# A change to a kernel

A Trainium2 kernel in raw Bass. Each change is traced through the code before it is run; then its result is given, and at the end why.

## The inputs

From the reference program:

~~~python
D_MODEL = 1024
BATCH = 1
SEQ = 512
DEPTH = 1
N_META = 16
BLOCK = 128
PAD = BLOCK - N_META
WINDOW = 128
A_HEADS = 8
A_KV_HEADS = 2
A_HEAD_DIM = 64
B_HEADS = 8
B_HEAD_DIM = 64
B_Q_RANK = 256
B_KV_RANK = 128
IDX_HEADS = 4
IDX_DIM = 64
TOPK_MAX = 256
N_BUCKETS = 32
MAX_DISTANCE = 128
TOTAL_HEADS = A_HEADS + B_HEADS
D_FF = -(-8 * D_MODEL // (3 * 256)) * 256
EPS = 1e-6
NEG = -1e30
IN_WIDTHS = (A_HEADS * A_HEAD_DIM, A_KV_HEADS * A_HEAD_DIM, A_KV_HEADS * A_HEAD_DIM,
             B_Q_RANK, B_KV_RANK, IDX_HEADS * IDX_DIM, IDX_DIM, IDX_HEADS, 2 * D_MODEL)
IN_SPLITS = tuple(sum(IN_WIDTHS[:i + 1]) for i in range(len(IN_WIDTHS) - 1))
D_IN = sum(IN_WIDTHS)
HEAD_DIM = 64
A_HEADS_2 = D_MODEL // 256
A_V_DIM = 2 * HEAD_DIM
A_WIDTH = A_HEADS_2 * A_V_DIM
B_HEADS_2 = D_MODEL // 128
B_KV_HEADS = max(1, B_HEADS_2 // 4)
B_GROUP = B_HEADS_2 // B_KV_HEADS
B_WIDTH = B_HEADS_2 * HEAD_DIM
D_FF_2 = -(-8 * D_MODEL // (3 * 256)) * 256
VA_W = A_WIDTH
def setup_inputs(seed=0):
    out = dict(first_inputs(seed))
    for name, value in second_inputs(seed + 1).items():
        if name != "x":
            out[name + "_2"] = value
    return out
def setup_inputs(seed=0):
    import zlib
    import numpy as np
    out = dict(_drawn_inputs(seed))
    spreads = {}
    factors = {'b_gates': 8.0,
     'q_norm_g': 8.0,
     'kv_norm_g': 4.826,
     'idx_k_ln_g': 3.27,
     'idx_k_ln_b': 5.704,
     'sinks': 8.0,
     'norm_mix_2': 3.536,
     'lambda_q1_2': 8.0,
     'lambda_k1_2': 3.091,
     'subln_gain_2': 6.679,
     'sink_logits_2': 64.0,
     'norm_ffn_2': 4.061,
     'norm_final_2': 8.052,
     'lambda_q2_2': 8.0,
     'lambda_k2_2': 8.0}
    for name, (base, spread) in spreads.items():
        noise = np.random.default_rng([zlib.crc32(name.encode()), seed]).standard_normal(out[name].shape)
        drawn = base * np.exp(spread * noise) if base else spread * noise
        out[name] = jnp.asarray(drawn.astype(out[name].dtype))
    for name, factor in factors.items():
        out[name] = (out[name] * factor).astype(out[name].dtype)
    return out
~~~

## The kernel

This version passes the check below. Parts that the changes do not touch are left out, as marked.

~~~python
from contextlib import ExitStack
import numpy as np
import concourse.bass as bass
from concourse import mybir
F32 = mybir.dt.float32
F32R = mybir.dt.float32r
BF16 = mybir.dt.bfloat16
I32 = mybir.dt.int32
ACT = mybir.ActivationFunctionType
ALU = mybir.AluOpType
AX_X = mybir.AxisListType.X
P = 128
D = 1024
KD = D // P
# ... lines 15 to 17 left out
META = 16
NKEY = META + SEQ
# ... lines 20 to 24 left out
HD = 64
NH = 8
EPS = 1e-6
# ... lines 28 to 88 left out
ROW = {}
NROWS = 0
for _n, _s in ROWS:
    ROW[_n] = NROWS
# ... lines 93 to 95 left out
class Tally:
    def __init__(self, eng, sem):
        self.eng, self.sem, self.n, self.off = eng, sem, 0, 0
    def link(self, ins):
        ins.then_inc(self.sem, 1)
        self.n += 1
        self.eng.wait_ge(self.sem, self.off + self.n)
# ... lines 103 to 141 left out
GATE_START = {l: [n for n, c in enumerate(q) for _ in range(c)][0::4] for l, q in GATE_QUARTERS.items()}
GATE_DONE = {l: [n for n, c in enumerate(q) for _ in range(c)][3::4] for l, q in GATE_QUARTERS.items()}
assert all(sum(q) == 4 * 2 * KD for q in GATE_QUARTERS.values())
GATE_EARLY = 4
Y_NORM = [8, 10, 12, 14]
def build(nc, t, out):
    with ExitStack() as ctx:
        def sem(name):
            return ctx.enter_context(nc.semaphore(name))
# ... lines 151 to 157 left out
        def keep(name, shape, dt=F32):
            tensor, top[0] = at(name, shape, top[0], dt)
            return tensor
        hT = keep("hT", [P, KD, SEQ])
        stage = keep("stage", [P, 2, NFH * P])
        wh = keep("wh", [P, 2, NFH * P], F32R)
        wl = keep("wl", [P, 2, NFH * P], F32R)
        Rk = keep("Rk", [P, NKEY])
        R = Rk[:, META:NKEY]
        tmp = keep("tmp", [P, 2, SEQ])
        ident = keep("ident", [P, P])
        ones = keep("ones", [P, P])
        gvec = keep("gvec", [P, NROWS])
        bhalf = keep("bhalf", [P, 2 * KD])
        g12 = keep("g12", [P, KD])
        kvg = keep("kvg", [P, P])
        ikg = keep("ikg", [P, 2, HD])
        sinkb = keep("sinkb", [P, 2, NH])
        nsink = keep("nsink", [P, 2, NH])
        tab = keep("tab", [BUCKETS + 1, 2 * NH])
        wuv = keep("wuv", [P, NH * HD])
        wuk = keep("wuk", [P, NH * HD])
        ikz = keep("ikz", [P, 2, NKEY])
        kbm = ikz
# ... lines 182 to 187 stand in the diff
        st = keep("st", [P, 12, NH])
        rst = keep("rst", [P, 16])
        rs = keep("rs", [P, 16])
        lam = keep("lam", [P, 4])
        neglam = keep("neglam", [P, 1])
        subg = keep("subg", [P, 1])
        gate0 = top[0]
        gate = keep("gate", [P, 2 * KD, SEQ])
        xin, o = at("xin", [P, NB, D], gate0)
        metain, o = at("metain", [META, 2, D], o)
        junk, o = at("junk", [P, D], o)
        rows, o = at("rows", [NROWS, P], o)
        lam4, o = at("lam4", [P, 4, HD], o)
        lamj, o = at("lamj", [P, HD], o)
        meta_diag, o = at("meta_diag", [META, 2, META], o)
        assert o <= top[0]
        hn0 = top[0]
        hn = keep("hn", [P, 2, KD, NKEY], F32R)
# ... lines 206 to 218 left out
        squares, _ = at("squares", [P, D], ar0)
# ... lines 220 to 301 left out
        yout, _ = at("yout", [P, NB, D], gate0)
        psL = ctx.enter_context(nc.psum_tensor("psL", [P, 2, 512], F32))
        psS = ctx.enter_context(nc.psum_tensor("psS", [P, 4, 512], F32))
        def x_bank(k):
            return (psL[:, k % 2, :], psS[:, 2 + k % 2, :])[k // 2 % 2]
        def kz_banks(c):
            return psT if c % 2 else psL
        def vB_bank(c):
            return (psL[:, 0, :], psL[:, 1, :], psT[:, 0, :], psT[:, 1, :], psL[:, 0, :])[c]
        psT = ctx.enter_context(nc.psum_tensor("psT", [P, 2, 512], F32))
        def fin_bank(n, half):
            return ((psS[:, 2, :], psS[:, 3, :]), (psL[:, 0, :], psL[:, 1, :]), (psS[:, 0, :], psS[:, 1, :]), (psT[:, 0, :], psS[:, 2, :]))[n][half]
        def last_bank(half, b):
            return (psS if half else psL)[:, b, 0:HT]
        fA_row = nc.dram_tensor("bias_row_A", [NH, LEN_A], F32).ap()
        fB_row = nc.dram_tensor("bias_row_B", [NH, LEN_B], F32).ap()
        fA_dram = nc.dram_tensor("bias_by_distance_A", [P, NH, LEN_A + 1], F32).ap()
        fB_dram = nc.dram_tensor("bias_by_distance_B", [P, NH, LEN_B + 1], F32).ap()
        w_in = [sem(f"w_in{b}") for b in range(2)]
        hi = [sem(f"hi{b}") for b in range(2)]
        lo = [sem(f"lo{b}") for b in range(2)]
        mm = [sem(f"mm{b}") for b in range(2)]
        ev = [sem(f"ev{b}") for b in range(2)]
        x_in = [sem(f"x_in{q}") for q in range(4)]
        dve_own = sem("dve_own")
# ... lines 327 to 334 stand in the diff
        nat_t, nat_taken, nat_ok, key_t, key_taken, bqhi, bqlo = [
            sem(n) for n in "nat_t nat_taken nat_ok key_t key_taken bqhi bqlo".split()]
        kz_mm, kz_even, kz_odd, kz_zero, vB_mm, vB_a, vB_d, cm8_ok, biasM_ok, vm8_ok = [
            sem(n) for n in "kz_mm kz_even kz_odd kz_zero vB_mm vB_a vB_d cm8_ok biasM_ok vm8_ok".split()]
        lg_mm, lg_taken, lg_used = [sem(n) for n in "lg_mm lg_taken lg_used".split()]
        sel_ok, keys_zero = sem("sel_ok"), sem("keys_zero")
        th_ok = [sem(f"th_ok{b}") for b in range(2)]
        ph = {}
        for n in ("w1", "la", "df", "w2"):
            ph[n] = {k: sem(f"{n}_{k}") for k in "s neg p pt ptx pv meta es on".split()}
        oT_mm, o_hi, o_lo = [sem(n) for n in "oT_mm o_hi o_lo".split()]
        mix_ok, mix_hi, mix_lo, t_ok, hid_ok, hid_hi, hid_lo = [
            sem(n) for n in "mix_ok mix_hi mix_lo t_ok hid_ok hid_hi hid_lo".split()]
        h_sq, h_sq2, hg_hi, hg_lo = [sem(n) for n in "h_sq h_sq2 hg_hi hg_lo".split()]
        biasD_ok, biasW_ok, dist_ok, df_sum, y_sq, lam_e = [
            sem(n) for n in "biasD_ok biasW_ok dist_ok df_sum y_sq lam_e".split()]
        recip_ok, kbm_ok = sem("recip_ok"), sem("kbm_ok")
        hg_ok, xt_sum, xt_hi, xt_lo = [sem(n) for n in "hg_ok xt_sum xt_hi xt_lo".split()]
        ws_sum, ws_hi, ws_lo = [sem(n) for n in "ws_sum ws_hi ws_lo".split()]
        acc_x, acc_y, out_x, out_y, out_z, gate_ok = [sem(n) for n in "acc_x acc_y out_x out_y out_z gate_ok".split()]
        fin_gain, fin_rms, fin_out = sem("fin_gain"), sem("fin_rms"), sem("fin_out")
        last_mm, last_add, last_sq, last_sum_ok = sem("last_mm"), sem("last_add"), sem("last_sq"), sem("last_sum_ok")
        fin_t, fin_ok = [sem("fin_t0"), sem("fin_t1")], [sem("fin_ok0"), sem("fin_ok1")]
# ... lines 358 to 363 left out
        def _(sp):
            def load(name, i, b, src, col, piece=0, width=P):
                kc = KC[name]
                slot = stage[:, b, 0:kc * P].rearrange("p (k n) -> p k n", k=kc)
                if piece == 0 and not (name == "kv1" and isinstance(i, int) and i == 0):
# ... lines 369 to 371 left out
            XQ = D // 4
            for q in range(4):
                sp.dma_start(xin[:, :, q * XQ:(q + 1) * XQ], t["x"][0].rearrange("(n p) d -> p n d", p=P)[:, :, q * XQ:(q + 1) * XQ]).then_inc(x_in[q], 16)
                if q == 1:
                    load("kv1", 0, 0, win1, kv_cols[0])
            for name, n in ROWS[1:]:
                src = t[name].rearrange("a (k p) -> (a k) p", p=P) if len(t[name].shape) == 2 else t[name].rearrange("(k p) -> k p", p=P)
                sp.dma_start(rows[ROW[name]:ROW[name] + n, :], src).then_inc(rows_in, 16)
# ... lines 380 to 396 left out
            def layer_rest(l, win, gates_at, wa, wb, wo, wg, wu, wd):
# ... lines 398 to 406 left out
                for part, ab in enumerate("abc"):
# ... lines 408 to 438 left out
                sp.wait_ge(fin_ok[1], by_scalar)
                sp.dma_start(out[0, n * P:(n + 1) * P, :], yout[:, n, :]).then_inc(fin_out, 16)
            sp.wait_ge(fin_out, NB * 16)
        @block.gpsimd
        def _(pool):
            own = Tally(pool, pool_own)
            own.link(pool.memset(ident[:], 0.0))
            own.link(pool.affine_select(out=ident[:], in_=ident[:], compare_op=ALU.not_equal, fill=1.0, base=0,
                                        pattern=[[-1, P]], channel_multiplier=1))
            own.link(pool.memset(mine8[:], 1.0))
            own.link(pool.affine_select(out=mine8[:], in_=mine8[:], compare_op=ALU.is_ge, fill=0.0, base=0,
                                        pattern=[[-META, NH]], channel_multiplier=1))
# ... lines 451 to 457 stand in the diff
            for tile_ in (akz, ikz):
                for g in range(2):
                    pool.memset(tile_[(1 - g) * HD:(2 - g) * HD, g, :], 0.0).then_inc(keys_zero, 1)
                    zeroed += 1
                    pool.wait_ge(keys_zero, zeroed)
            for tile_ in (cn, ikn, avn):
                pool.memset(tile_[:, MC, :], 0.0)
            own.link(pool.memset(causal[:], 0.0))
            pool.affine_select(out=causal[:], in_=causal[:], compare_op=ALU.is_ge, fill=NEG, base=NKEY - P,
                               pattern=[[-1, NKEY]], channel_multiplier=1).then_inc(zeros, 1)
            for q in range(4):
                pool.wait_ge(x_in[q], 16)
            for l, name in enumerate(("sinks", "sink_logits_2")):
# ... lines 471 to 473 left out
            for n, name in enumerate(("idx_k_ln_g", "idx_k_ln_b")):
                pool.dma_start(ikg[:, n, :], bass.AP(tensor=t[name].tensor, offset=0, ap=[[0, P], [1, HD]])).then_inc(vec_in, 16)
            for n, name in enumerate(("lambda_q1_2", "lambda_k1_2", "lambda_q2_2", "lambda_k2_2")):
# ... lines 477 to 536 left out
            pool.memset(m8d[:, :, 4 * META:], 0.0).then_inc(zeros, 1)
# ... lines 538 to 545 left out
            def stack_maps_meta(u):
# ... lines 547 to 550 left out
                pool.tensor_copy(m8d[:, i % 2, h * META:(h + 1) * META], W6[:, u % 3, 0, 0:META]).then_inc(ph["df"]["meta"], 1)
# ... lines 552 to 574 left out
            pool.wait_ge(zeros, 2)
# ... lines 576 to 594 left out
        def _(act):
            act.preload_act_table(ACT.Exp)
            act.dma_start(rows[0:KD, :], t["attn_norm_g"].rearrange("a (k p) -> (a k) p", p=P)).then_inc(g1_in, 16)
            act.dma_start(metain[:, 0, :], t["meta_tokens"]).then_inc(meta_in, 16)
            act.dma_start(metain[:, 1, :], t["meta_tokens_2"]).then_inc(meta_in, 16)
            def high(name, i, b):
                act.wait_ge(w_in[b], 16 * (LOAD0[name] + LOADS[name]) + i * (16 * LOADS[name]))
                if not (name == "kv1" and isinstance(i, int) and i == 0):
                    act.wait_ge(mm[b], PAIR0[name] + i)
                n = KC[name] * P
                act.activation(wh[:, b, 0:n], stage[:, b, 0:n], ACT.Copy).then_inc(hi[b], 1)
# ... lines 606 to 614 left out
                elif PAIRS[name] > 2:
                    with act.Fori(0, PAIRS[name] - 1) as i:
                        high(name, i, 1)
                        high_next(name, i, False)
                high(name, PAIRS[name] - 1, 1)
                high_next(name, PAIRS[name] - 1, True)
            for k in range(KD):
                act.wait_ge(x_t, k + 1)
                if k == 0:
                    act.wait_ge(gvec_ok, 1)
                g = ROW["attn_norm_g"] + k
                act.activation(hn[:, 0, k, META:], x_bank(k), ACT.Copy, scale=gvec[:, g:g + 1])
# ... lines 627 to 637 stand in the diff
                act.activation(junk[:], xin[:, n, :], ACT.Square, accum_out=st[:, 0, n:n + 1]).then_inc(x_sq, 1)
            high("kv1", 1, 0)
            high("kv1", 1, 1)
            high_next("kv1", 1, True)
            act.wait_ge(lam_sum, 1)
            act.activation(lam[:, 2:4], lam[:, 0:2], ACT.Exp).then_inc(lam_e, 1)
            only_high("bq1")
            high("iq1", 0, 1)
            act.wait_ge(ssq_in, 1)
            for k in range(2):
                g = ROW["q_norm_g"] + k
                act.activation(bqg[:, 0, k, :], bqT[:, k, :], ACT.Copy, scale=gvec[:, g:g + 1]).then_inc(bqhi, 1)
# ... lines 650 to 654 left out
            act.activation(cT[:, META:NKEY], psS[:, 0, :], ACT.Copy)
            act.activation(cT[:, 0:META], psT[:, 0, 0:META], ACT.Copy).then_inc(key_taken, 1)
# ... lines 657 to 694 left out
            def softmax_unit(p, u, tile, col):
                act.wait_ge(p["neg"], u + 1)
                act.activation(tile, tile, ACT.Exp, bias=negm[:, col:col + 1], scale=-1.0,
                               accum_out=rsum[:, col:col + 1]).then_inc(p["p"], 1)
            def sink_part(p, l, i):
                act.wait_ge(p["es"], 2 * i + 1)
                act.activation(st[:, 3, :], st[:, 2, :], ACT.Exp).then_inc(p["es"], 1)
            def take_turn(p, n, width, dst):
# ... lines 703 to 705 left out
                act.activation(dst[:, n % 2, 0:width], psT[:, n % 2, 0:width], ACT.Copy).then_inc(p["ptx"], 1)
            def heads_high(m, dst, gain=1.0, before={}):
                for i in range(NB):
# ... lines 709 to 711 left out
                    act.activation(dst[:, 0, :, i * P:(i + 1) * P], psS[:, i, :].rearrange("p (c q) -> p c q", c=4),
                                   ACT.Copy, scale=gain).then_inc(o_hi, 1)
# ... lines 714 to 724 left out
            def odd_keys(c):
                act.wait_ge(kz_mm, c + 1)
                act.activation(as_halves(kz[HD:P, 2 * c + 1, :], NKEY), kz_banks(c)[HD:P, :, 0:NKEY // 2], ACT.Copy).then_inc(kz_odd, 1)
# ... lines 728 to 730 left out
            for c in (1, 3):
                act.wait_ge(vB_mm, c + 1)
                act.activation(vB[:, c, :], vB_bank(c), ACT.Copy).then_inc(vB_a, 1)
# ... lines 734 to 741 left out
            def branches(l):
                name, m0 = f"br{l}", (l - 1) * KD
                def pair(i, last):
# ... lines 745 to 748 left out
                    act.activation(mix[:, 0, bass.ds(i, 1), :], mix32[:, 2, :], ACT.Copy).then_inc(mix_hi, 1)
# ... lines 750 to 753 left out
            def squares_and_gain(name, norm, grow):
                def chunk(i, b):
                    act.wait_ge(ev[b], PAIR0[name] + i + 1)
                    act.wait_ge(h_sq2, 2 * i + (squares_cleared(norm) + b))
                    act.activation(hn[:, 0, bass.ds(2 * i + b, 1), META:], hT[:, bass.ds(2 * i + b, 1), :], ACT.Copy,
                                   scale=gvec[:, bass.ds(2 * i + (grow + b), 1)]).then_inc(hg_hi, 1)
                    act.activation(sq[:], hT[:, bass.ds(2 * i + b, 1), :], ACT.Square).then_inc(h_sq, 1)
                    act.activation(hg[:, bass.ds(2 * i + b, 1), :], hT[:, bass.ds(2 * i + b, 1), :], ACT.Copy,
                                   scale=gvec[:, bass.ds(2 * i + (grow + b), 1)]).then_inc(hg_ok, 1)
# ... lines 763 to 770 left out
            def sum_high(pair, half):
# ... lines 772 to 775 left out
                act.activation(wsh[:, cols], wsum[:, cols], ACT.Copy).then_inc(ws_hi, 1)
            def second_high(name, i):
                act.wait_ge(w_in[1], 16 * (LOAD0[name] + LOADS[name]) + i * (16 * LOADS[name]))
                act.wait_ge(mm[1], PAIR0[name] + i)
                act.activation(wh[:, 1, SEQ:2 * SEQ], stage[:, 1, SEQ:2 * SEQ], ACT.Copy).then_inc(hi[1], 1)
            def token_sum_high(l, n):
                act.wait_ge(xt_sum, 4 * (l - 1) + n + 1)
                act.activation(xt[:, 0, TOKEN_SUMS[n]], (ta, tb)[n % 2][:], ACT.Copy).then_inc(xt_hi, 1)
            def inner_high(i, f0):
                act.wait_ge(hid_ok, f0 + i + 1)
                act.activation(hid[:, 0, i, :], ft[:, 4, :], ACT.Copy).then_inc(hid_hi, 1)
            def swiglu(l, part):
# ... lines 788 to 814 left out
                for i, n in pairs_:
                    last = i == pairs_[-1][0]
                    act.wait_ge(acc_x, 3 * n + 1)
                    act.activation(part_x[:, 0:HT], psS[:, 0, 0:HT], ACT.Copy).then_inc(out_x, 1)
                    high(name, i + 1, 0)
                    act.wait_ge(mm[1], PAIR0[name] + i + 1)
                    act.activation(part_z[:, 0:HT], psS[:, 3, 0:HT], ACT.Copy).then_inc(out_z, 1)
                    act.wait_ge(acc_y, 2 * n + 1)
                    act.activation(part_z[:, HT:], psS[:, 2, 0:HT], ACT.Copy).then_inc(out_y, 1)
                    high(name, i + 1, 1)
                    act.wait_ge(acc_x, 3 * n + 2)
                    act.activation(part_x[:, HT:], psS[:, 0, 0:HT], ACT.Copy).then_inc(out_x, 1)
# ... lines 827 to 846 left out
            def chunk1(i, b):
# ... lines 848 to 850 left out
                act.activation(hn[:, 0, n, META:], hT[:, n, :], ACT.Copy, scale=g12[:, n]).then_inc(hg_hi, 1)
                act.activation(tmp[:, 0, :], hT[:, n, :], ACT.Square)
                act.activation(tmp[:, 1, :], hT[:, n, :], ACT.Square,
                               scale=gvec[:, bass.ds(2 * i + (ROW["final_norm_g"] + b), 1)]).then_inc(h_sq, 1)
# ... lines 855 to 861 left out
            act.activation(hn[:, 0, :, 0:META], metaT[:, 1, :, :], ACT.Copy).then_inc(mhi, 1)
# ... lines 863 to 865 left out
            def middle_meta():
# ... lines 867 to 869 left out
                act.activation(kbm[:, :, NEAR + META:], kbz[:, :, META + NEAR:NKEY], ACT.Copy).then_inc(kbm_ok, 1)
# ... lines 871 to 908 left out
            def chunk2(i, b):
# ... lines 910 to 912 left out
                act.activation(hgf[:, bass.ds(2 * i + b, 1), :], hT[:, bass.ds(2 * i + b, 1), :], ACT.Copy,
                               scale=gvec[:, bass.ds(2 * i + (ROW["norm_final_2"] + b), 1)]).then_inc(fin_gain, 1)
# ... lines 915 to 934 left out
            def last_gain(half, b):
                cols = slice(half * HT, (half + 1) * HT)
                g = ROW["norm_final_2"] + KD - 2 + b
                act.activation(hgf[:, KD - 2 + b, cols], hT[:, KD - 2 + b, cols], ACT.Copy, scale=gvec[:, g:g + 1]).then_inc(fin_gain, 1)
            def rows_out(n, half):
                act.wait_ge(fin_rms, n // 2 + 1)
                act.wait_ge(fin_t[half], n + 1)
                act.activation(yout[:, n, half * SEQ:(half + 1) * SEQ], fin_bank(n, half), ACT.Copy, scale=rs[:, n:n + 1]).then_inc(fin_ok[1], 1)
# ... lines 943 to 955 left out
        def _(v):
            dv = Tally(v, dve_own)
            def spread(ap, width):
                return ap.unsqueeze(2).broadcast_to([ap.shape[0], ap.shape[1], width])
# ... lines 960 to 977 left out
            def rsqrt(x, y, n, parts=P, done=None):
                step = rst[0:parts, 0:n]
                c = 3 / 8
                dv.link(v.tensor_scalar(y.bitcast(I32), x.bitcast(I32), -0.5, RSQRT_SEED, ALU.mult, ALU.add))
                dv.link(v.tensor_tensor(step, y, y, ALU.mult))
                dv.link(v.tensor_tensor(step, step, x, ALU.mult))
                dv.link(v.scalar_tensor_tensor(out=step, in0=step, scalar=-10 / 3, in1=step, op0=ALU.add, op1=ALU.mult))
                dv.link(v.scalar_tensor_tensor(out=y, in0=step, scalar=5.0, in1=y, op0=ALU.add, op1=ALU.mult))
                dv.link(v.scalar_tensor_tensor(out=step, in0=y, scalar=-0.5 * c ** 3, in1=y, op0=ALU.mult, op1=ALU.mult))
                dv.link(v.tensor_tensor(step, step, x, ALU.mult))
                ins = v.scalar_tensor_tensor(out=y, in0=step, scalar=1.5 * c, in1=y, op0=ALU.add, op1=ALU.mult)
                if done:
                    ins.then_inc(done[0], 1)
                    v.wait_ge(*done)
                else:
                    dv.link(ins)
            def diagonals(dst, r):
                for n in range(NB):
                    ins = v.tensor_scalar(dst[:, n, :], ident[:], r[:, n:n + 1], None, ALU.mult)
                return ins
            def x_low(k):
                g = ROW["attn_norm_g"] + k
                v.wait_ge(x_taken, k + 1)
                v.scalar_tensor_tensor(out=hn[:, 1, k, META:], in0=hT[:, k, :], scalar=gvec[:, g:g + 1],
                                       in1=hn[:, 0, k, META:].bitcast(F32), op0=ALU.mult, op1=ALU.subtract).then_inc(xlo, 1)
            v.wait_ge(gvec_t, 1)
            v.tensor_copy(gvec[:, 0:KD], psT[:, 1, 0:KD]).then_inc(gvec_ok, 1)
            v.wait_ge(gvec_ok, 1)
            def meta_low(count):
                v.wait_ge(mhi, count)
# ... lines 1008 to 1051 stand in the diff
                b0 = ROW["b_gates"]
                g = ROW["subln_gain_2"]
                dv.link(v.tensor_scalar(subg[:], gvec[:, g:g + 1], 1.0 - LAMBDA0, None, ALU.mult))
                g1, g2 = ROW["final_norm_g"], ROW["norm_mix_2"]
                dv.link(v.tensor_tensor(g12[:], gvec[:, g1:g1 + KD], gvec[:, g2:g2 + KD], ALU.mult))
                dv.link(v.tensor_scalar(bhalf[:], gvec[:, b0:b0 + 2 * KD], 0.5, None, ALU.mult))
                v.wait_ge(lam_in, 64)
                dv.link(v.tensor_tensor_reduce(out=lamj[:], in0=lam4[:, 0, :], in1=lam4[:, 1, :], scale=1.0, scalar=0.0,
                                               op0=ALU.mult, op1=ALU.add, accum_out=lam[:, 0:1]))
                dv.link(v.tensor_tensor_reduce(out=lamj[:], in0=lam4[:, 2, :], in1=lam4[:, 3, :], scale=1.0, scalar=0.0,
                                               op0=ALU.mult, op1=ALU.add, accum_out=lam[:, 1:2]))
                v.memset(lamj[:, 0:1], 0.0).then_inc(lam_sum, 1)
                v.wait_ge(f_mm, 1)
                v.tensor_copy(fA[:], psL[0:NH, 0, 0:LEN_A]).then_inc(fA_ok, 1)
                v.wait_ge(f_mm, 2)
                v.tensor_copy(fB[:, 0:512], psL[0:NH, 1, :])
                v.tensor_copy(fB[:, 512:LEN_B], psT[0:NH, 0, 0:LEN_B - 512]).then_inc(fA_ok, 1)
            def take_keys(name, i, b, dst):
                done(name, i, b)
                v.tensor_tensor(as_halves(dst, NKEY), psS[:, 2 * b:2 * b + 2, 0:NKEY // 2], as_halves(Rk[:], NKEY), ALU.mult).then_inc(ev[b], 1)
            def take_scaled(name, i, b, dst, by, scale=1.0):
                done(name, i, b)
                v.scalar_tensor_tensor(out=dst, in0=psL[:, b, :], scalar=scale, in1=by, op0=ALU.mult, op1=ALU.mult).then_inc(ev[b], 1)
            def split_keys(name, i, b, dst, again=0):
                done(name, i, b)
                for g in range(2):
# ... lines 1078 to 1084 stand in the diff
            keys = [bkvT[:], ikwT[:], None, avT[:]]
            for i in range(2):
                if i:
                    low("kv1", i, 1)
                if i:
                    split_keys("kv1", i, 0, akz)
                    low_next("kv1", i, True)
                else:
                    take_keys("kv1", i, 0, keys[2 * i])
                take_keys("kv1", i, 1, keys[2 * i + 1])
                if i == 0:
                    start_rest()
# ... lines 1097 to 1109 left out
            v.wait_ge(zeros, 1)
            v.wait_ge(nat_t, 1)
            for n, dst in enumerate((cn, ikn, avn)):
                dv.link(v.tensor_copy(dst[:, 0:NB, :], psS[:, n, :].rearrange("p (c f) -> p c f", c=NB)))
                ins = v.tensor_copy(dst[0:META, MC, :], psT[0:META, 0, n * P:(n + 1) * P])
# ... lines 1115 to 1120 left out
            dv.link(v.tensor_reduce(st[:, 6, 0:NC], t5, AX_X, ALU.add))
            low("aq1", 0, 0, ())
            dv.link(v.tensor_scalar(st[:, 7, 0:NC], st[:, 6, 0:NC], 1.0 / P, EPS, ALU.mult, ALU.add))
            rsqrt(st[:, 7, 0:NC], rs[:, 0:NC], NC)
            take_scaled("iq1", 0, 0, iqT[:, 0, :], R)
            dv.link(v.tensor_tensor(cn[:], cn[:], spread(rs[:, 0:NC], P), ALU.mult))
# ... lines 1127 to 1149 left out
            for g in range(2):
                mine = slice(g * HD, (g + 1) * HD)
# ... lines 1152 to 1157 left out
            diagonals(diag, rs[:, 0:4]).then_inc(diag_ok, 1)
# ... lines 1159 to 1178 left out
            v.tensor_copy(sq[:], psT[:, 1, :]).then_inc(R_ok, 1)
# ... lines 1180 to 1209 left out
            def biased(p, u, tile, scores, bias, most, col):
                v.tensor_tensor_reduce(out=tile, in0=scores, in1=bias, scale=-1.0, scalar=most, op0=ALU.add, op1=ALU.min,
                                       accum_out=negm[:, col:col + 1]).then_inc(p["neg"], 1)
            def sink_sum(p, l, i):
                v.wait_ge(p["neg"], NH * (i + 1))
                v.tensor_tensor(st[:, 2, :], sinkb[:, l, :], negm[:, i * NH:(i + 1) * NH], ALU.add).then_inc(p["es"], 1)
            def sink_normed(p, i, dst, turns):
# ... lines 1217 to 1220 left out
                v.tensor_tensor(dst[:, i, :].rearrange("p (h d) -> p h d", h=NH), psS[:, 2 * (i % 2) + 1, :].rearrange("p (h d) -> p h d", h=NH),
                                spread(st[:, 5, :], HD), ALU.mult).then_inc(p["on"], 1)
            def heads_low(m, dst, gain=1.0, before=None):
                for i in range(NB):
# ... lines 1225 to 1228 left out
                    v.scalar_tensor_tensor(out=dst[:, 1, :, c], in0=psS[:, i, :].rearrange("p (c q) -> p c q", c=4), scalar=gain,
                                           in1=dst[:, 0, :, c].bitcast(F32), op0=ALU.mult, op1=ALU.subtract).then_inc(o_lo, 1)
# ... lines 1231 to 1258 left out
            v.tensor_tensor(vM[:].rearrange("p (h d) -> p h d", h=NH), vB_bank(NB).rearrange("p (h d) -> p h d", h=NH),
                            spread(mine8[:], HD), ALU.mult).then_inc(vB_d, 1)
            def stack_meta(p, u, cols, dst):
# ... lines 1262 to 1265 left out
                v.tensor_copy(dst[:, i % 2, h * META:(h + 1) * META], cols).then_inc(p["meta"], 1)
            units = list(latent_units())
            p = ph["la"]
            for j in range(len(units) + 5):
                if j < len(units):
# ... lines 1271 to 1273 left out
                    if j >= 3:
                        v.wait_ge(p["pt"], TURN[NH][j - 3] + 1)
                        v.wait_ge(p["meta"], j - 2)
# ... lines 1277 to 1280 left out
                if j >= NH + 4 and (j - 4) % NH == 0:
# ... lines 1282 to 1284 left out
                    v.tensor_tensor(on[:, i, :].rearrange("p (h d) -> p h d", h=NH), psL[:, i % 2, :].rearrange("p (h d) -> p h d", h=NH),
                                    spread(st[:, 5, :], HD), ALU.mult).then_inc(p["on"], 1)
# ... lines 1287 to 1311 left out
            def gain_low(n, count, gains, grow):
                v.wait_ge(hg_hi, count + 1)
                v.scalar_tensor_tensor(out=hn[:, 1, bass.ds(n, 1), META:], in0=hT[:, bass.ds(n, 1), :], scalar=gains[:, bass.ds(n + grow, 1)],
                                       in1=hn[:, 0, bass.ds(n, 1), META:].bitcast(F32), op0=ALU.mult, op1=ALU.subtract).then_inc(hg_lo, 1)
# ... lines 1316 to 1381 left out
            def swiglu(l, part, head=None):
                name, f0, pairs_ = f"gu{l}{'abc'[part]}", before_part(l, part), gate_pairs(l, part)
                first, pair0 = pairs_[0]
                for i in range(first):
                    if i == 0:
# ... lines 1387 to 1389 left out
                        diagonals(diag, rs[:, 0:4]).then_inc(diag_ok, 1)
                        low_next(name, i, False)
                        v.wait_ge(bcast, head[1])
                        v.tensor_copy(R, psT[:, 1, :]).then_inc(R_ok, 1)
# ... lines 1394 to 1473 left out
            out_project(1, 0, 0, ROW["ffn_norm_g"])
# ... lines 1475 to 1493 left out
            meta_low(2)
            for i in range(PAIRS["dn1c"]):
                end_pair(i, i == PAIRS["dn1c"] - 1)
            low("kv2", 0, 1)
            new_rms(3)
            dv.link(v.tensor_tensor(st[:, 9, 0:4], rs[:, 0:4], rs[:, 0:4], ALU.mult))
            dv.link(v.tensor_tensor(st[:, 9, 0:4], st[:, 9, 0:4], psT[:, 1, 4:8], ALU.mult))
            dv.link(v.tensor_scalar(st[:, 9, 0:4], st[:, 9, 0:4], 1.0 / D, EPS, ALU.mult, ALU.add))
            rsqrt(st[:, 9, 0:4], rs[:, 4:8], 4)
            dv.link(v.tensor_tensor(rs[:, 8:12], rs[:, 0:4], rs[:, 4:8], ALU.mult))
            diag2 = tmp[:, 0, :].rearrange("p (n c) -> p n c", n=NB)
            diagonals(diag, rs[:, 0:4])
# ... lines 1506 to 1511 stand in the diff
            keys = [kaT[:, c, :] for c in range(4)] + [vaT[:, c, :] for c in range(4)] + [None, vbT[:]]
            for i in range(PAIRS["kv2"]):
                if i:
                    low("kv2", i, 1)
                if i == PAIRS["kv2"] - 1:
                    split_keys("kv2", i, 0, kbz, META)
                else:
                    take_keys("kv2", i, 0, keys[2 * i])
                if i:
                    low_next("kv2", i, i == PAIRS["kv2"] - 1)
                take_keys("kv2", i, 1, keys[2 * i + 1])
                if i < 4:
                    for n in (2 * i, 2 * i + 1):
                        g = ROW["final_norm_g"] + n
                        dv.link(v.scalar_tensor_tensor(out=hT[:, n, :], in0=hT[:, n, :], scalar=gvec[:, g:g + 1], in1=tmp[:, 1, :],
# ... lines 1527 to 1536 left out
            v.tensor_tensor(vaM[:].rearrange("p (h d) -> p h d", h=4), psT[:, 0, :].rearrange("p (h d) -> p h d", h=4),
                            spread(mine8[:, 0:4], P), ALU.mult).then_inc(nat_taken, 1)
# ... lines 1539 to 1541 left out
            for g in range(2):
                ins = v.tensor_tensor(vbM[:, g * NEAR:(g + 1) * NEAR].rearrange("p (h d) -> p h d", h=4),
                                      psT[:, 1, g * HD:(g + 1) * HD].unsqueeze(1).broadcast_to([P, 4, HD]), spread(mine8[:, 4 * g:4 * g + 4], HD), ALU.mult)
            ins.then_inc(nat_taken, 1)
            for name, dst in (("qa2", qaT), ("qb2", qbT)):
                for i in range(2):
                    if i or name == "qb2":
                        low(name, i, 1)
                    if i or name == "qb2":
                        take_scaled(name, i, 0, dst[:, 2 * i, :], R, QSCALE)
                    low_next(name, i, i == 1)
                    take_scaled(name, i, 1, dst[:, 2 * i + 1, :], R, QSCALE)
            p = ph["df"]
            def reciprocal_of(u):
                v.wait_ge(ph["df"]["p"], 2 * u + 2)
                v.reciprocal(st[:, 6, 0:1], rsum[:, 2 * u + 1:2 * u + 2]).then_inc(recip_ok, 1)
            for j in range(16 + 5):
                if j < 16:
                    i, h = divmod(j, 4)
                    for m in range(2):
# ... lines 1562 to 1566 left out
                        if j >= 3 and m == 0:
                            v.wait_ge(p["pt"], TURN[4][j - 3] + 1)
                            v.wait_ge(p["meta"], j - 2)
# ... lines 1570 to 1580 left out
                if j >= 8 and j % 4 == 0:
# ... lines 1582 to 1586 left out
                    v.tensor_tensor(yn[:, i, :].rearrange("p (h d) -> p h d", h=4), psL[:, i % 2, :].rearrange("p (h d) -> p h d", h=4),
                                    spread(st[:, 7, 0:4], P), ALU.mult).then_inc(p["on"], 1)
# ... lines 1589 to 1591 left out
            for j in range(len(units) + 6):
                if j < len(units):
# ... lines 1594 to 1596 left out
                    if j >= 3:
                        v.wait_ge(p["pt"], TURN[NH][j - 3] + 1)
                        v.wait_ge(p["meta"], j - 2)
# ... lines 1600 to 1606 left out
                if j - 1 in Y_NORM:
                    i = Y_NORM.index(j - 1)
                    v.wait_ge(y_sq, 2 * i + 1)
                    v.tensor_reduce(st[:, 8 + i // 2, 4 * (i % 2):4 * (i % 2) + 4], sq[:].rearrange("p (h d) -> p h d", h=4), AX_X, ALU.add).then_inc(y_sq, 1)
                if j == Y_NORM[-1] + 2:
# ... lines 1612 to 1616 left out
                    v.tensor_tensor(y16, y16, spread(rs[:], P), ALU.mult).then_inc(ph["df"]["es"], 1)
# ... lines 1618 to 1646 left out
            def rows_out(n):
                v.wait_ge(fin_t[0], n + 1)
                v.tensor_scalar(yout[:, n, 0:SEQ], fin_bank(n, 0), rs[:, n:n + 1], None, ALU.mult).then_inc(fin_ok[0], 1)
# ... lines 1650 to 1660 left out
            v.tensor_scalar(hgf[:, KD - 2, HT:], hT[:, KD - 2, HT:], gvec[:, g:g + 1], None, ALU.mult).then_inc(fin_gain, 1)
# ... lines 1662 to 1667 left out
        def _(pe):
            def product(name, i, b, x, meta=0, made=None, between={}):
                pe.wait_ge(lo[b], PAIR0[name] + i + 1)
                if not (name == "kv1" and isinstance(i, int) and i == 0):
                    pe.wait_ge(ev[b], PAIR0[name] + i)
                kc = KC[name]
                parts = [(psL[:, b, :], META, NKEY)] if x is hn else [(psL[:, b, :], 0, SEQ)]
                if meta:
                    half = NKEY // 2
                    parts = [(psS[:, 2 * b + 1, 0:half], half, NKEY), (psS[:, 2 * b, 0:half], 0, half)]
                for m, (dst, c0, c1) in enumerate(parts):
                    if m and meta > 1:
                        pe.wait_ge(mlo, meta - 1)
                    for k in range(kc):
                        if (m, k) in between:
                            between[m, k]()
                        if made and m == 0:
                            pe.wait_ge(made[0], made[1] + k + 1)
                        for n, (w, part) in enumerate(((wh, 0), (wh, 1), (wl, 0))):
                            ins = pe.matmul(dst, w[:, b, k * P:(k + 1) * P], x[:, part, k, c0:c1], start=k + n == 0, stop=k == kc - 1 and n == 2)
                ins.then_inc(mm[b], 1)
            def products(name, x, first=0, meta=0, made=None):
# ... lines 1690 to 1697 left out
                else:
                    for i in range(first, PAIRS[name]):
                        for b in range(2):
                            product(name, i, b, x, meta=meta)
            def half_product(dst, weights, c0, x, add=False):
                whi, wlo = weights
                for k in range(KD // 2):
                    cols = slice(c0 + k * P, c0 + (k + 1) * P)
                    for n, (w, part) in enumerate(((whi, 0), (whi, 1), (wlo, 0))):
                        ins = pe.matmul(dst, w[:, cols], x(part, k), start=not add and k + n == 0, stop=k == KD // 2 - 1 and n == 2, skip_group_check=True)
                return ins
            def gate_pair(name, i, n, l):
                first, second, mixed = (wh[:, 0], wl[:, 0]), (wh[:, 1], wl[:, 1]), (wsh[:], wsl[:])
                x, y, z = psS[:, 0, 0:HT], psS[:, 2, 0:HT], psS[:, 3, 0:HT]
                def rows_of(k0, t0):
                    return lambda part, k: hn[:, part, k0 + k, META + t0:META + t0 + HT]
# ... lines 1714 to 1730 left out
                half_product(y, mixed, 2 * SEQ, rows_of(KD // 2, HT), add=True).then_inc(acc_y, 1)
                pe.wait_ge(out_x, 2 * n + 2)
                half_product(x, mixed, 3 * SEQ, token_sums(2), add=True).then_inc(acc_x, 1)
                for b in range(2):
                    product(name, i + 1, b, hn)
            def sums(which, col):
                for n in range(NB):
                    ins = pe.matmul(psT[:, 1, col + n:col + n + 1], which[:, n * P:(n + 1) * P], ones[:, 0:1], start=True, stop=True)
                return ins
            def spread_rms(bank, d):
                return pe.matmul(psT[:, bank, :], ones[:], d.rearrange("p n c -> p (n c)"), start=True, stop=True)
            pe.wait_ge(consts, 1)
# ... lines 1743 to 1754 stand in the diff
            def x_columns(k0, k1):
                for k in range(k0, k1):
                    if k % 2 == 0:
                        pe.wait_ge(x_in[k // 2], 16)
                    if k >= 4:
                        pe.wait_ge(x_taken, k - 3)
# ... lines 1761 to 1772 stand in the diff
            pe.matmul(psT[0:NH, 0, 0:LEN_B - 512], tab[:, NH:2 * NH], hotB[:, 512:LEN_B], start=True, stop=True).then_inc(f_mm, 1)
            products("kv1", hn, first=1, meta=1)
            pe.wait_ge(fA_ok, 2)
            products("bq1", hn)
            pe.wait_ge(ev[1], PAIR0["kv1"] + 2)
            pe.wait_ge(ev[0], PAIR0["kv1"] + 2)
            for n, src in enumerate((bkvT, ikwT, avT)):
                for c in range(NB):
                    pe.transpose(psS[:, n, c * P:(c + 1) * P], src[:, META + c * P:META + (c + 1) * P], ident[:])
                ins = pe.transpose(psT[0:META, 0, n * P:(n + 1) * P], src[:, 0:META], ident[:])
            ins.then_inc(nat_t, 1)
            products("iq1", hn)
# ... lines 1785 to 1787 left out
            product("aq1", 0, 0, hn)
            product("aq1", 0, 1, hn)
            pe.wait_ge(nat_ok, 2)
            pe.wait_ge(nat_taken, 1)
            for n, src in enumerate((cn, ikn)):
                for c in range(NB):
                    pe.transpose(psS[:, n, c * P:(c + 1) * P], src[:, c, :], ident[:])
                ins = pe.transpose(psS[:, 3, 0:META] if n else psT[:, 0, 0:META], src[0:META, MC, :], ident[0:META, 0:META])
# ... lines 1796 to 1816 left out
            product("aq1", 1, 0, hn, between={(0, 4 + n): logits(n) for n in range(4)})
# ... lines 1818 to 1829 left out
            def gate_quarters(l, j, part):
                name, before, count = f"gates{l}", sum(GATE_QUARTERS[l][:j]), (GATE_QUARTERS[l] + [0, 0])[j]
                mine = range(before, before + count - count // 2) if part == 0 else range(before + count - count // 2, before + count)
                mine = [quarter for quarter in mine if l == 2 or quarter >= GATE_EARLY]
# ... lines 1834 to 1921 left out
            for j in range(len(units) + 4):
# ... lines 1923 to 1935 left out
                for n, u, i in turns_at(j - 2):
                    if u is None:
                        pe.wait_ge(p["meta"], NH * (i + 1))
# ... lines 1939 to 2016 left out
            pe.transpose(psT[:, 1, 0:P], vm8[:, 4].rearrange("p h m -> p (h m)"), ident[:]).then_inc(nat_t, 1)
# ... lines 2018 to 2021 left out
            for j in range(16 + 4):
# ... lines 2023 to 2032 left out
                for n, u, i in turns_at(j - 2, 4):
                    if u is None:
                        pe.wait_ge(p["meta"], 4 * (i + 1))
# ... lines 2036 to 2056 left out
            for j in range(len(units) + 4):
# ... lines 2058 to 2078 left out
                for n, u, i in turns_at(j - 2):
                    if u is None:
                        pe.wait_ge(p["meta"], NH * (i + 1))
# ... lines 2082 to 2169 left out
~~~

## The check

Each version is built for the chip and then run in the instruction-level simulator with its race detector on. The run must end, and the outputs must be finite and agree with the reference within bounds. A version can fail by a data race, a semaphore race, a deadlock, NaN or inf, wrong values, a read of memory that it has not written, or a refusal by the build. The simulator fills memory that was never written with NaN and refuses most reads of bytes that still belong to an earlier tile.

## Change 1, to the kernel above

~~~diff
--- before.py
+++ after.py
@@ -182,6 +182,7 @@
         cm8 = keep("cm8", [P, NH, META])
         mine8 = keep("mine8", [P, NH])
         metaT = keep("metaT", [P, 2, KD, META])
+        Rmeta = keep("Rmeta", [P, 2, META])
         iwn = keep("iwn", [P, NB, 4])
         negm = keep("negm", [P, 2 * NB * NH])
         rsum = keep("rsum", [P, 2 * NB * NH])
@@ -327,8 +328,8 @@
         pool_own = sem("pool_own")
         meta_in, g1_in, rows_in, tab_in, vec_in, wuk_in, lam_in, lam_sum = [
             sem(n) for n in "meta_in g1_in rows_in tab_in vec_in wuk_in lam_in lam_sum".split()]
-        consts, zeros, gvec_t, gvec_ok, x_t, x_taken, xlo, x_sq, meta_ok, meta_t, metaT_ok, mhi, mlo = [
-            sem(n) for n in "consts zeros gvec_t gvec_ok x_t x_taken xlo x_sq meta_ok meta_t metaT_ok mhi mlo".split()]
+        consts, zeros, gvec_t, gvec_ok, x_t, x_taken, xlo, x_sq, meta_t, metaT_ok, mhi, mlo = [
+            sem(n) for n in "consts zeros gvec_t gvec_ok x_t x_taken xlo x_sq meta_t metaT_ok mhi mlo".split()]
         f_mm, fA_ok, f_row, f_out, biasA_in, biasB_in = [sem(n) for n in "f_mm fA_ok f_row f_out biasA_in biasB_in".split()]
         diag_ok, bcast, R_ok, ssq_in, ssq_mm = [
             sem(n) for n in "diag_ok bcast R_ok ssq_in ssq_mm".split()]
@@ -451,7 +452,7 @@
             own.link(pool.affine_select(out=mine8[:], in_=mine8[:], compare_op=ALU.is_ge, fill=0.0, base=META - 1,
                                         pattern=[[META, NH]], channel_multiplier=-1))
             own.link(pool.memset(tab[BUCKETS:BUCKETS + 1, :], NEG))
-            own.link(pool.memset(Rk[:, 0:META], 1.0))
+            own.link(pool.memset(st[:, 0, 0:6], 1.0))
             pool.memset(ones[:], 1.0).then_inc(consts, 1)
             pool.wait_ge(consts, 1)
             zeroed = 0
@@ -627,11 +628,13 @@
                 act.activation(hT[:, k, :], x_bank(k), ACT.Copy).then_inc(x_taken, 1)
                 if k == 3:
                     high("kv1", 0, 0)
+                if k == 5:
+                    act.wait_ge(metaT_ok, 1)
+                    act.activation(hn[:, 0, :, 0:META], metaT[:, 0, :, :], ACT.Copy).then_inc(mhi, 1)
             high("kv1", 0, 1)
-            act.wait_ge(metaT_ok, 1)
-            act.activation(hn[:, 0, :, 0:META], metaT[:, 0, :, :], ACT.Copy).then_inc(mhi, 1)
             for q in range(4):
                 act.wait_ge(x_in[q], 16)
+            act.wait_ge(consts, 1)
             for n in range(NB - 1):
                 if n:
                     act.wait_ge(x_sq, n)
@@ -1008,44 +1011,46 @@
                 v.tensor_tensor(hn[:, 1, :, 0:META], metaT[:, count - 1, :, :], hn[:, 0, :, 0:META].bitcast(F32), ALU.subtract).then_inc(mlo, 1)
             def meta_squares(n):
                 dv.link(v.tensor_tensor_reduce(out=squares[0:META, :], in0=metain[:, n, :], in1=metain[:, n, :], scale=1.0, scalar=0.0,
-                                               op0=ALU.mult, op1=ALU.add, accum_out=st[0:META, 1, n:n + 1]))
+                                               op0=ALU.mult, op1=ALU.add, accum_out=st[0:META, 0, 4 + n:5 + n]))
+            def meta_gain(l, name):
+                return v.tensor_tensor(metaT[:, l, :, :], psT[:, 0, l * P:(l + 1) * P].rearrange("p (k m) -> p k m", k=KD),
+                                       spread(gvec[:, ROW[name]:ROW[name] + KD], META), ALU.mult)
             x_low(0)
             x_low(1)
+            v.wait_ge(consts, 1)
             v.wait_ge(meta_in, 32)
             meta_squares(0)
             x_low(2)
             x_low(3)
+            v.wait_ge(meta_t, 1)
+            meta_gain(0, "attn_norm_g").then_inc(metaT_ok, 1)
             low("kv1", 0, 0)
             meta_squares(1)
-            dv.link(v.tensor_scalar(st[0:META, 1, 2:4], st[0:META, 1, 0:2], 1.0 / D, EPS, ALU.mult, ALU.add))
-            rsqrt(st[0:META, 1, 2:4], rs[0:META, 0:2], 2, META)
-            v.wait_ge(consts, 1)
-            for n in range(2):
-                v.tensor_scalar(meta_diag[:, n, :], ident[0:META, 0:META], rs[0:META, n:n + 1], None, ALU.mult).then_inc(meta_ok, 1)
-            for k in range(4, KD):
-                x_low(k)
+            x_low(4)
+            x_low(5)
+            meta_low(1)
+            x_low(6)
+            x_low(7)
             low("kv1", 0, 1)
             v.wait_ge(gvec_t, 2)
             v.tensor_copy(gvec[:, KD:], psT[:, 1, KD:NROWS]).then_inc(gvec_ok, 1)
             v.wait_ge(gvec_ok, 2)
-            v.wait_ge(meta_t, 1)
-            for l, name in enumerate(("attn_norm_g", "norm_mix_2")):
-                ins = v.tensor_tensor(metaT[:, l, :, :], psT[:, 0, l * P:(l + 1) * P].rearrange("p (k m) -> p k m", k=KD),
-                                      spread(gvec[:, ROW[name]:ROW[name] + KD], META), ALU.mult)
-            ins.then_inc(metaT_ok, 1)
-            meta_low(1)
+            meta_gain(1, "norm_mix_2").then_inc(metaT_ok, 1)
             for q in range(4):
                 v.wait_ge(x_in[q], 16)
             for n in range(NB - 1, NB):
                 dv.link(v.tensor_tensor_reduce(out=squares[:], in0=xin[:, n, :], in1=xin[:, n, :], scale=1.0, scalar=0.0,
                                                op0=ALU.mult, op1=ALU.add, accum_out=st[:, 0, n:n + 1]))
             v.wait_ge(x_sq, NB - 1)
-            dv.link(v.tensor_scalar(st[:, 0, 4:8], st[:, 0, 0:4], 1.0 / D, EPS, ALU.mult, ALU.add))
-            rsqrt(st[:, 0, 4:8], rs[:, 0:4], 4)
-            v.wait_ge(consts, 1)
+            dv.link(v.tensor_scalar(st[:, 1, 0:6], st[:, 0, 0:6], 1.0 / D, EPS, ALU.mult, ALU.add))
+            rsqrt(st[:, 1, 0:6], rs[:, 0:6], 6)
+            for n in range(2):
+                v.tensor_scalar(meta_diag[:, n, :], ident[0:META, 0:META], rs[0:META, 4 + n:5 + n], None, ALU.mult)
             diagonals(diag, rs[:, 0:4]).then_inc(diag_ok, 1)
             low("kv1", 1, 0)
             v.wait_ge(bcast, 1)
+            v.tensor_copy(Rk[:, 0:META], psT[:, 0, 2 * P:2 * P + META])
+            v.tensor_copy(Rmeta[:], psT[:, 0, 2 * P:2 * P + 2 * META].rearrange("p (l m) -> p l m", l=2))
             v.tensor_copy(R, psT[:, 1, :]).then_inc(R_ok, 1)
             v.wait_ge(R_ok, 1)
             def start_rest():
@@ -1078,7 +1083,7 @@
                     mine, other = slice(g * HD, (g + 1) * HD), slice((1 - g) * HD, (2 - g) * HD)
                     if again:
                         v.memset(dst[other, g, :], 0.0)
-                        v.tensor_copy(dst[mine, g, NKEY:NKEY + again], psS[mine, 2 * b, 0:again])
+                        v.tensor_tensor(dst[mine, g, NKEY:NKEY + again], psS[mine, 2 * b, 0:again], Rk[mine, 0:again], ALU.mult)
                     ins = v.tensor_tensor(as_halves(dst[mine, g, 0:NKEY], NKEY), psS[mine, 2 * b:2 * b + 2, 0:NKEY // 2],
                                           as_halves(Rk[mine, :], NKEY), ALU.mult)
                 ins.then_inc(ev[b], 1)
@@ -1506,6 +1511,7 @@
             diagonals(diag2, rs[:, 8:12]).then_inc(diag_ok, 1)
             low_next("kv2", 0, False)
             v.wait_ge(bcast, 4)
+            v.tensor_copy(Rk[:, 0:META], Rmeta[:, 1, :])
             v.tensor_copy(R, psT[:, 1, :])
             v.tensor_copy(tmp[:, 1, :], psT[:, 0, :]).then_inc(R_ok, 1)
             v.wait_ge(R_ok, 4)
@@ -1743,12 +1749,13 @@
             pe.wait_ge(g1_in, 16)
             pe.transpose(psT[:, 1, 0:KD], rows[0:KD, :], ident[0:KD, 0:KD]).then_inc(gvec_t, 1)
             def meta_columns():
-                pe.wait_ge(meta_ok, 2)
+                pe.wait_ge(meta_in, 32)
                 for l in range(2):
                     for k in range(KD):
                         c = l * P + k * META
-                        ins = pe.matmul(psT[:, 0, c:c + META], metain[:, l, k * P:(k + 1) * P], meta_diag[:, l, :], start=True, stop=True)
+                        ins = pe.transpose(psT[:, 0, c:c + META], metain[:, l, k * P:(k + 1) * P], ident[0:META, 0:META])
                 ins.then_inc(meta_t, 1)
+            def other_gains():
                 pe.wait_ge(rows_in, 16 * (len(ROWS) - 1))
                 pe.wait_ge(gvec_ok, 1)
                 pe.transpose(psT[:, 1, 0:NROWS], rows[:], ident[0:NROWS, 0:NROWS]).then_inc(gvec_t, 1)
@@ -1761,12 +1768,16 @@
                     for n in range(NB):
                         ins = pe.transpose(x_bank(k)[:, n * P:(n + 1) * P], xin[:, n, k * P:(k + 1) * P], ident[:])
                     ins.then_inc(x_t, 1)
-            x_columns(0, KD)
-            product("kv1", 0, 0, hn, meta=2, made=(xlo, 0), between={(0, 6): meta_columns})
+            x_columns(0, 4)
+            meta_columns()
+            x_columns(4, KD)
+            product("kv1", 0, 0, hn, meta=2, made=(xlo, 0), between={(1, 4): other_gains})
             def spread_first():
                 pe.wait_ge(diag_ok, 1)
+                pe.wait_ge(gvec_ok, 2)
+                pe.matmul(psT[:, 0, 2 * P:2 * P + 2 * META], ones[0:META, :], meta_diag[:].rearrange("p l m -> p (l m)"), start=True, stop=True)
                 spread_rms(1, diag).then_inc(bcast, 1)
-            product("kv1", 0, 1, hn, meta=1, between={(1, 2): spread_first})
+            product("kv1", 0, 1, hn, meta=1, between={(1, 5): spread_first})
             pe.wait_ge(tab_in, 48)
             pe.matmul(psL[0:NH, 0, 0:LEN_A], tab[:, 0:NH], hotA[:], start=True, stop=True).then_inc(f_mm, 1)
             pe.matmul(psL[0:NH, 1, :], tab[:, NH:2 * NH], hotB[:, 0:512], start=True, stop=True)
~~~

### Trace

**Step 1. Hunks in order.**
- `Rmeta = keep("Rmeta", [P, 2, META])`: 128 bytes more per partition.
- Semaphore `meta_ok` is removed.
- Pool: the ones memset of `Rk[:, 0:META]` becomes a ones memset of `st[:, 0, 0:6]`.
- ACT: the `metaT_ok` wait and the meta high copy move into the loop at `k == 5`, and a `consts` wait is added.
- DVE: meta squares accumulate into `st[0:META, 0, 4:6]`. `meta_gain` is split into two increments of `metaT_ok`. One `rsqrt` of six columns replaces two, and `meta_diag` moves later. `Rk[:, 0:META]` and `Rmeta` are copied from `psT[:, 0, 256:288]`.
- `split_keys`: the `again` copy is now multiplied by `Rk`.
- Layer 2: `Rk[:, 0:META]` is reloaded from `Rmeta`.
- PE: meta columns become transposes, issued between `x_columns(0, 4)` and `x_columns(4, KD)`. `other_gains` sits at (1, 4). `spread_first` moves to (1, 5) and gains a matmul into `psT[:, 0, 256:288]`.

**Step 2. Space and removed names.** The space total cannot be formed from the printed lines, and the growth is 128 bytes. `meta_ok` had its increments in the removed `meta_diag` loop and its wait in `meta_columns`. Both are gone, and no other printed line names it.

**Step 3. The arithmetic.** Previously the meta tokens were normalised by `meta_diag` before the product, and `Rk` held 1 there. Now the transposes give raw tokens, `meta_gain` applies the gain, and the rms must come through `Rk`. The new matmul has `ones[0:META, :]` (K=16, M=128) against `meta_diag` viewed as [16, 32]. Each output column (l, m) is the sum over p of ident[p, m]·rs[p, 4+l], which is rs[m, 4+l] on every partition. `take_keys` and `split_keys` both multiply by `Rk`, and the `again` columns now do too. The values are consistent.

**Step 4. Uninitialised rows?** `rsqrt(st[:, 1, 0:6], rs[:, 0:6], 6)` runs on 128 partitions, while columns 4 and 5 are written by DVE only on partitions 0-15. The Pool memset supplies 1.0 on the rest, so nothing is NaN. Could that memset land after an accumulator write? It is linked on Pool ahead of the `consts` increment. DVE has `v.wait_ge(consts, 1)` before `meta_squares(0)`, and ACT has `act.wait_ge(consts, 1)` before its squares. Ordered.

**Step 5. Start-up waits, by hand.** PE: `x_columns(0, 4)` raises `x_t` to 4, needing only `x_in`. `meta_columns` needs only `meta_in` 32, then sets `meta_t` to 1. DVE: `x_low(3)` needs `x_taken` 4, which ACT gives at k=3. Then `meta_t` 1 is met and `metaT_ok` becomes 1. ACT at k=5 needs `x_t` 6. PE at k=5 needs `x_taken` 2, which is met. ACT raises `x_taken` to 6 before waiting for `metaT_ok` 1, so DVE's `x_low(5)` passes, and `meta_low(1)` then meets `mhi` 1. `x_low(6)` and `x_low(7)` follow ACT's k=6 and k=7. PE's product 0,0 has its m=1 half waiting `mlo` 1, raised by `meta_low(1)`. No cycle.

**Step 6. Later waits.** DVE waits `gvec_t` 2 after `low("kv1", 0, 1)`. PE raises it from `other_gains` at (1, 4) of product 0,0, which needs `rows_in` and `gvec_ok` 1. Then `gvec_ok` becomes 2, the squares run, and `x_sq` 3 comes from ACT after `high("kv1", 0, 1)`. `diag_ok` becomes 1, and PE proceeds at (1, 5) of product 0,1. Closed without a deadlock.

**Step 7. `metaT[:, 1]`.** It is now signalled by `metaT_ok` 2, which no printed line awaits. ACT's only printed read of it comes after `act.wait_ge(lam_sum, 1)`, whose increment DVE issues later than `meta_gain(1, ...)` with linked instructions between. That orders it. `meta_low(1)` reads `metaT[:, 0]` after `mhi` 1, which itself follows `metaT_ok` 1.

**Step 8. psT bank 0: reads before the spread.** `meta_gain(0)` and `meta_gain(1)` read columns 0-255. The new PE write to columns 256-287 comes after `pe.wait_ge(diag_ok, 1)`, and `diag_ok` is incremented after `meta_gain(1)` and several links. The `gvec_ok` 2 wait alone would not cover `meta_gain(1)`, but `diag_ok` does.

**Step 9. psT bank 0: reads after the spread.** What holds PE off this bank while DVE reads it? DVE does:
`v.wait_ge(bcast, 1)`, then `v.tensor_copy(Rk[:, 0:META], psT[:, 0, 2 * P:2 * P + META])` and the `Rmeta` copy, then the copy that increments `R_ok`.
PE after `bcast`: k=5..7 of product 0,1 into psS banks 2 and 3, `pe.wait_ge(tab_in, 48)`, one matmul into `psL[0:NH, 0]`, one into `psL[0:NH, 1]`, and then
`pe.matmul(psT[0:NH, 0, 0:LEN_B - 512], ...)`.
The diff hunk ends at line 1772 and this matmul is line 1773, so no hidden line sits between. `tab_in` is by name and count a DMA count; nothing printed ties it to `R_ok`. PE awaits no DVE semaphore between its `bcast` increment and this write: the next is `fA_ok`, after it.

In the earlier version DVE's last reads of bank 0 were the two gain products, finished before `diag_ok`. After `bcast` DVE read only bank 1, so line 1773 needed no wait. The new copies read bank 0 after `bcast`, and that order is gone.

**Step 10. Does it count if the columns differ?** `LEN_B` is not printed, so byte overlap with columns 256-287 is not settled. The Trainium skill's PSUM page says that a TensorE write and a VectorE read in the same bank and 32-partition quadrant at one time collide whatever the address, with wrong data in the read. The matmul writes partitions 0-7, quadrant 0 of bank 0, and both copies read all 128 partitions. DVE may be late: `low("kv1", 1, 0)` stands before its `bcast` wait, behind ACT's `high("kv1", 1, 0)`. PE has only nine matmuls plus two before it writes. Nothing orders the pair either way.

**Step 11. Remaining places.** In layer 2, `Rk[:, 0:META]` is rewritten by DVE before the `R_ok` increment and `v.wait_ge(R_ok, 4)`, and the printed readers of `Rk` are on DVE. `Rmeta` was written long before. `meta_diag` lives in the gate area. Its PE read precedes the `bcast` increment; the gate writes are in left-out lines. `rs[:, 4:6]` is consumed into `meta_diag` before `rs[:, 0:NC]` is rewritten, with DVE's wait on `bcast` 1, which follows `diag_ok`, between the two.

**Step 12. Weighing.** Values, start-up waits and initialisation hold. The fault found is the unordered pair on psT bank 0: DVE's `Rk`/`Rmeta` copies against PE's `hotB` tail matmul. The forecast is a data race reported there. The doubt is whether the detector acts on a shared bank if the columns prove disjoint.

Verdict before the run: it fails with a data race (chance of passing: 22 in 100).

### Result

The version failed with a data race.

~~~text
PsumBankConflict: PSUM bank conflict (core 0): DVE READ(psT) and the earlier PE WRITE(psT) both use PSUM bank 6, partitions 0-31, and nothing orders them: the earlier instruction is PE instruction #151 and engine DVE is only synchronized with PE instructions through #139.
Prior Instruction I-7184 :  PE Matmult out=[dt.float32@psT_set:[[1024, 8], [1, 143]]] in=[dt.float32@hotB_131_set+512:[[655, 33], [1, 143]], dt.float32@tab_64_set+8:[[16, 33], [1, 8]]] start_tensor_calc=True stop_tensor_calc=True tile_size=(64, 32) tile_position=(0, 0)  update:S[f_mm]++1
Current Instruction I-3483 : DVE TensorCopy wait:S[bcast]>=1 out=[dt.float32@Rk_53_set:[[528, 128], [1, 16]]] in=[dt.float32@psT_set+256:[[1024, 128], [1, 16]]] 
~~~

## Trying a fix

Step 9 found it: PE #151, the `hotB` tail matmul into `psT`, lands in bank 6, partitions 0-31, against DVE's `Rk` copy after `bcast`; DVE knows PE only through #139. PE must await `R_ok` 1, which also follows the `Rmeta` copy.

~~~diff
--- before.py
+++ after.py
@@ -1782,4 +1782,5 @@
             pe.matmul(psL[0:NH, 0, 0:LEN_A], tab[:, 0:NH], hotA[:], start=True, stop=True).then_inc(f_mm, 1)
             pe.matmul(psL[0:NH, 1, :], tab[:, NH:2 * NH], hotB[:, 0:512], start=True, stop=True)
+            pe.wait_ge(R_ok, 1)
             pe.matmul(psT[0:NH, 0, 0:LEN_B - 512], tab[:, NH:2 * NH], hotB[:, 512:LEN_B], start=True, stop=True).then_inc(f_mm, 1)
             products("kv1", hn, first=1, meta=1)
~~~

`R_ok` rises after both bank reads, so the tail write follows them. DVE reaches it through `bcast`, already issued, and `low("kv1", 1, 0)`, which likely needs only the finished product 0,0; no cycle appears. Later printed `R_ok` increments are on DVE and follow the first, so the count is safe. No count or space changes. The remaining doubt is a second fault hidden in the moved start-up work or in left-out lines. Chance of passing: 86 in 100.

The patched version passed the check.

The run confirms that the wait on `R_ok` 1 orders both bank reads before the tail write and brings no deadlock; the patched version was not run on a chip. It cures the fault and keeps the change. PE gives up running the tail matmul beside DVE's copies. The same wait right after product 0,1 would serve too, but would also hold the two psL matmuls. The forecast's needs of `low` guess at left-out lines.

## Why change 1 failed

The rule that decides, in the message and on the Trainium skill's PSUM page, goes by bank and 32-partition quadrant, not by address. In the older kernel DVE read only bank 1 of psT between `bcast` and its wait for `f_mm` 2; its earlier bank 0 reads came before `diag_ok`, which PE awaits. On a chip the pair, if it overlaps in time, raises `PSUM_COLLISION` and may spoil the read.

The trace in hindsight. The verdict was right. Step 9 decided it, finding both instructions and the missing wait; step 10 supplied the bank rule.

Step 9 has three false details. "k=5..7 of product 0,1 into psS banks 2 and 3": at m=1 and b=1 the destination is `psS[:, 2 * b, 0:half]`, bank 2 alone. "the next is `fA_ok`": `products("kv1", hn, first=1, meta=1)` comes first, and its `product` waits on `lo[0]` and `ev[0]`. Both are after the tail matmul, so the finding stands. "After `bcast` DVE read only bank 1": `start_rest` also copies psT bank 0 into `fB`, but only after `f_mm` 2, which the tail matmul itself raises, so that read is ordered.

The nine matmuls plus two recount correctly. The result settles step 10's doubt: `LEN_B - 512` is 143, so the write covers columns 0-142 and the columns are disjoint, and the detector objects all the same. Step 2's space total and step 11's gate writes rested on left-out lines.

To carry over. When a change adds or moves an access to a PSUM bank, list every access by another engine to that bank and quadrant, at any column, and find what orders each of them before or after it.
